# A change to a kernel

A Trainium2 kernel in raw Bass. Each change is traced through the code before it is run; then its result is given, and at the end why.

## The inputs

From the reference program:

~~~python
D_MODEL = 1024
BATCH = 1
SEQ = 256
DEPTH = 1
N_META = 16
NORM_EPS = 1e-5
GLA_HEADS = 4
GLA_KEY = D_MODEL // 2
GLA_VAL = D_MODEL
GLA_DK = GLA_KEY // GLA_HEADS
GLA_DV = GLA_VAL // GLA_HEADS
GLA_GATE_RANK = 16
GLA_GATE_NORM = 16.0
GLA_CHUNK = 64
RWKV_HEAD = 64
RWKV_WIDTH = D_MODEL
RWKV_HEADS = RWKV_WIDTH // RWKV_HEAD
RWKV_DECAY_RANK = 64
RWKV_A_RANK = 64
RWKV_GATE_RANK = 160
RWKV_GN_EPS = 64e-5
N_EXPERTS = 32
TOP_K = 4
D_EXPERT = D_MODEL
SWIGLU_LIMIT = 7.0
SWIGLU_ALPHA = 1.702
IN_SPLITS = (GLA_KEY, GLA_KEY, GLA_VAL, GLA_VAL, GLA_GATE_RANK,
             RWKV_WIDTH, RWKV_WIDTH, RWKV_WIDTH, RWKV_DECAY_RANK, RWKV_A_RANK, RWKV_GATE_RANK,
             D_MODEL, D_MODEL)
D_IN = sum(IN_SPLITS)
kernel_name = 'hybrid_gla_rwkv7_moe_block'
~~~

The reference program's inputs, by name, type and shape:

~~~text
x: float32 [1, 256, 1024]
meta_tokens: float32 [16, 1024]
norm_mix_g: float32 [1, 1024]
w_in: float32 [1, 1024, 8496]
w_gla_a2: float32 [1, 16, 512]
b_gla_a: float32 [1, 512]
gla_norm_g: float32 [1, 256]
w_gla_o: float32 [1, 1024, 1024]
mu_r: float32 [1, 1024]
mu_k: float32 [1, 1024]
mu_v: float32 [1, 1024]
mu_w: float32 [1, 64]
mu_a: float32 [1, 64]
mu_g: float32 [1, 160]
w_decay2: float32 [1, 64, 1024]
b_decay: float32 [1, 1024]
w_a2: float32 [1, 64, 1024]
b_a: float32 [1, 1024]
w_gate2: float32 [1, 160, 1024]
k_k: float32 [1, 1024]
k_a: float32 [1, 1024]
r_k: float32 [1, 16, 64]
ln_x_g: float32 [1, 1024]
ln_x_b: float32 [1, 1024]
w_rwkv_o: float32 [1, 1024, 1024]
w_out: float32 [1, 1024, 1024]
norm_ffn_g: float32 [1, 1024]
w_router: float32 [1, 1024, 32]
b_router: float32 [1, 32]
w_exp_gu: float32 [1, 32, 1024, 2048]
b_exp_gu: float32 [1, 32, 2048]
w_exp_down: float32 [1, 32, 1024, 1024]
b_exp_down: float32 [1, 32, 1024]
norm_final_g: float32 [1024]
~~~

## The kernel

This version passes the check below. Parts that the changes do not touch are left out, as marked.

~~~python
import concourse.bass as bass
from concourse import mybir
from contextlib import ExitStack
import numpy as np
P = 128
D = 1024
SEQ = 256
N_META = 16
T = SEQ + N_META
KC = D // P
CHUNK = 64
PAD = -N_META % CHUNK
NCHUNK = (T + PAD) // CHUNK
TP = NCHUNK * CHUNK
GH, GDK, GDV = 4, 128, 256
HEAD = 64
NORM_EPS = 1e-5
RWKV_GN_EPS = 64e-5
GATE_NORM = 16.0
DECAY_SCALE = float(np.exp(-0.5))
NE = 32
TOPK = 4
FE = 1024
LIMIT = 7.0
ALPHA = 1.702
SLOTS = 64
BLOCKS = SEQ // SLOTS
ITEMS = NE + SEQ * TOPK // SLOTS + 1
PIECE = 4096
RING = 6
TILE = 32
LEVELS = 5
PARAMS = {}
# ... lines 34 to 39 left out
NPARAM = _at
MU = PARAMS["mu_r"]
CONSTS = {}
# ... lines 43 to 47 left out
NCONST = _at
MOE_CONSTS = {}
# ... lines 50 to 53 left out
NMOE_CONST = _at
def constants():
# ... lines 56 to 66 left out
    slots = np.tile(np.arange(SLOTS)[None, :], (P, 2))
# ... lines 68 to 71 left out
def block_kernel(nc, A):
    f32, i32, u32 = mybir.dt.float32, mybir.dt.int32, mybir.dt.uint32
    ALU, ACT, AX = mybir.AluOpType, mybir.ActivationFunctionType, mybir.AxisListType
    ds = bass.ds
    with ExitStack() as ctx:
        ctx.enter_context(nc.allow_non_contiguous_dma("rows of a piece"))
        FLOATS = 53000
        arena = ctx.enter_context(nc.sbuf_tensor("arena", [P, FLOATS], f32))
        ps = ctx.enter_context(nc.psum_tensor("ps", [P, 8 * 512], f32))
        sems = {}
        def sem(name):
            if name not in sems:
                sems[name] = ctx.enter_context(nc.semaphore(name))
            return sems[name]
        def at(off, *shape):
            n = int(np.prod(shape))
            assert off + n <= FLOATS
            v = arena[:, off:off + n]
            if len(shape) == 2:
                v = v.rearrange("p (a b) -> p a b", a=shape[0])
            elif len(shape) == 3:
                v = v.rearrange("p (a b c) -> p a b c", a=shape[0], b=shape[1])
            return v
        def bank(b, *shape):
            n = int(np.prod(shape))
            v = ps[:, 512 * b:512 * b + n]
            if len(shape) == 2:
                v = v.rearrange("p (a b) -> p a b", a=shape[0])
            elif len(shape) == 3:
                v = v.rearrange("p (a b c) -> p a b c", a=shape[0], b=shape[1])
            return v
        used = [0]
        def take(n):
            used[0] += n
            return used[0] - n
# ... lines 107 to 121 left out
        def late(n):
            if isinstance(n, int) and n == NCHUNK:
                return at(o_late + 4 * SEQ // CHUNK * TP, 4 * SEQ // CHUNK, CHUNK)
            return late_rows[:, :, ds(CHUNK * n, CHUNK)]
        def in_rows(x):
            return x.rearrange("p u (b t) -> p u b t", t=CHUNK)
        def by_unit(n):
            return late(n).rearrange("p (u b) t -> p u b t", u=4)
        par = at(o_par, NPARAM)
        om = at(o_om, NPARAM - MU)
        def pcol(name, m=0, n=P):
            return par[0:n, PARAMS[name] + m:PARAMS[name] + m + 1]
        def omcol(name, m=0, n=P):
            c = PARAMS[name] - MU + m
            return om[0:n, c:c + 1]
        def const(name, n):
            return at(o_const + CONSTS[name], n)
        ident, ones, half_ones = const("ident", P), const("ones", P), const("half_ones", P)
# ... lines 140 to 146 left out
        def piece(j, n, w):
            return at(ring[j], n, w)
# ... lines 149 to 151 left out
        GA = slice(32, 48)
# ... lines 153 to 175 left out
        g_ffn = at(o_u, D)
        mused = [o_gv]
        def mtake(n):
            mused[0] += n
            assert mused[0] <= o_gv + 5 * KC * TP
            return mused[0] - n
# ... lines 182 to 184 left out
        b_dn = at(mtake(D), D)
        assert mused[0] <= o_ra
        mused[0] = o_ra
        u2 = at(mtake(2 * D), 2, D)
        b_gu = at(mtake(2 * FE), 2 * FE)
        assert mused[0] <= o_rr
        acc = at(mtake(2 * D), 2, D)
        g_fin = at(mtake(D), D)
        before = at(o_mc + MOE_CONSTS["before"], P)
        slot_ids = at(o_mc + MOE_CONSTS["slot_ids"], BLOCKS * 2 * SLOTS)
        row_id = at(o_mc + MOE_CONSTS["row_id"], 1)
        ids = at(o_mc + MOE_CONSTS["ids"], P)
        logits, chosen, comb, pos = (at(mtake(2 * NE), 2, NE) for _ in range(4))
        rs2 = at(mtake(2), 2)
# ... lines 199 to 201 left out
        probs, negmax, psums = at(mtake(8), 2, 4), at(mtake(2), 2), at(mtake(2), 2)
        one_hot, weighted = (at(mtake(2 * TOPK * NE), 2, TOPK, NE) for _ in range(2))
# ... lines 204 to 211 left out
        combT = at(mtake(2 * P), 2, P)
        sel = at(mtake(SLOTS), SLOTS)
        gat = at(mtake(2 * SLOTS), 2, SLOTS)
        scat = at(mtake(4 * SLOTS), 2, 2 * SLOTS)
        lused = [o_late]
        def ltake(n):
            lused[0] += n
            assert lused[0] <= o_late + 3 * KC * SEQ
            return lused[0] - n
        scatT = at(ltake(2 * P), 2, P)
        xg = at(ltake(512), 512)
        xT = at(ltake(512), 4, 2, SLOTS)
        h_gate, h_sig, h_up = (at(ltake(512), 512) for _ in range(3))
        actT = at(ltake(512), 4, 2, SLOTS)
        ye = at(ltake(512), 512)
# ... lines 227 to 229 left out
            def __init__(self, eng, name):
                self.eng, self.sem, self.base, self.n = eng, sem(name), 0, 0
            def done(self, ins):
                ins.then_inc(self.sem, 1)
                self.n += 1
            def wait(self):
                self.eng.wait_ge(self.sem, self.base + self.n)
            def link(self, ins):
                self.done(ins)
                self.wait()
            def enter(self, i, per):
                self.start, self.n, self.per = self.n, 0, per
                self.base = self.start + i * per
            def leave(self, trips):
                assert self.n == self.per, (self.n, self.per)
                self.base, self.n = 0, self.start + trips * self.per
        PRODUCTS = {"h_sumsq": 1, "small_projected": 2, "lora_projected": 8, "gate_projected": 4, "g_sumsq": 1, "y_sum": 1, "y_sumsq": 1, "bonus_sum": 1, "out_gate": 1, "logits": 1, "h2_sumsq": 1, "h2_turned": 2, "counted": 1, "items_spread": 1, "comb_turned": 1, "dn_bias": 1}
        def product(name, n=1):
            names = list(PRODUCTS)
            return sum(PRODUCTS[x] for x in names[:names.index(name)]) + n
        def credit(eng, *names):
            for name in names:
                eng.sem_inc(sem(name), 1)
        def after(eng, name, n):
            eng.wait_ge(sem(name), n + 1)
        def apart(eng, name):
            eng.sem_inc(sem(name), 1)
        block = ctx.enter_context(nc.Block())
        A_ = A
        @block.sync
        def _(sp):
# ... lines 261 to 275 left out
            with sp.Fori(1, KC // 2) as i:
                for odd, j, first in ((0, 0, 1), (1, 3, 0)):
                    sp.wait_ge(sem(f"slot{j}_free"), first + i)
                    sp.dma_start(piece(j, KC, 384), A_["w_rwkv"][ds(2 * i + odd, 1)].rearrange("a p k n -> (a p) k n")
                                 ).then_inc(sem(f"slot{j}"), 16)
# ... lines 281 to 290 left out
            FREE = {0: 8, 1: 5, 2: 5, 3: 7, 4: 0, 5: 0}
            def first_load(j):
                if FREE[j]:
                    sp.wait_ge(sem(f"slot{j}_free"), FREE[j])
                if j < 4:
                    src = A_["w_gu"][0, 256 * j:256 * j + 256, :].rearrange("(k p) n -> p k n", p=P)
                    sp.dma_start(piece(j, 2, 2048), src).then_inc(sem(f"slot{j}"), 16)
                else:
                    src = A_["w_dn"][0, 512 * (j - 4):512 * (j - 4) + 512, :].rearrange("(k p) n -> p k n", p=P)
                    sp.dma_start(piece(j, 4, 1024), src).then_inc(sem(f"slot{j}"), 16)
# ... lines 301 to 309 left out
            sp.wait_ge(sem("items_ready"), 1)
# ... lines 311 to 326 left out
        def _(pe):
            mm, tr = nc.tensor.matmul, nc.tensor.transpose
            credit(pe, "act_turned")
            def project(dst, lhs, rhs):
                for k in range(KC):
                    last = mm(dst, lhs(k), rhs(k), start=(k == 0), stop=(k == KC - 1))
                return last
            pe.wait_ge(sem("params_loaded"), 32)
            pe.wait_ge(sem("h_squared"), 1)
            project(bank(0, T), lambda k: ones, lambda k: rv_sq[:, k, :]).then_inc(sem("product"), 1)
# ... lines 337 to 341 left out
            last.then_inc(sem("product"), 1)
            project(bank(2, T), lambda k: small[:, k, 128:256], lambda k: uT[:, k, :]).then_inc(sem("product"), 1)
# ... lines 344 to 352 left out
                   ).then_inc(sem("product"), 1)
# ... lines 354 to 357 left out
                   ).then_inc(sem("product"), 1)
# ... lines 359 to 402 left out
            def fill(u):
                late_half(NCHUNK, 2, 2, 2 * u)
                late_half(NCHUNK, 2, 2, 2 * u + 1)
            def chunk_products(n, sn, c, sc, piece_at=None):
                prep, turn = n is not None, c is not None
                def since(name, k):
                    if not (isinstance(k, int) and k == 0):
                        pe.wait_ge(sem(name), k)
                def turned(b, src):
                    for m, h in pairs:
                        last = mm(bank(b, KC, CHUNK)[h, m, :], src[h, m, :], half_ident[h, :], start=True, stop=True)
                    last.then_inc(sem("turned"), 1)
                def level(l, second):
                    if second:
                        pe.wait_ge(sem("prod_ready"), LEVELS * n + l)
                    else:
                        pe.wait_ge(sem("inv_ready"), LEVELS * n + l)
                    apart(pe, "pe_passed")
                    for m, q in tiles:
                        if second:
                            last = mm(bank(5, KC, TILE)[q, m, :], prod[q, m, :], tileT[q, m, :], start=True, stop=True)
                        else:
                            last = mm(bank(4, KC, TILE)[q, m, :], low_at[q, l - 1, m, :], tile[q, m, :], start=True, stop=True)
                    last.then_inc(sem("step_product" if second else "level_product"), 1)
# ... lines 427 to 444 left out
                    last.then_inc(sem("product"), 1)
# ... lines 446 to 564 left out
            def by_head(src, name):
                for m in range(KC):
                    last = mm(bank(4, KC, SEQ)[:, m, :], half_ones, src[:, m, :], start=True, stop=True)
                last.then_inc(sem("product"), 1)
            def out_unit(odd, u, b0, src):
                w = piece(3 * odd, KC, 512)
                return project(bank(b0, 4, SEQ)[:, u, :], lambda k: w[:, k, P * u:P * u + P], lambda k: src[:, k, real])
# ... lines 572 to 595 left out
            last.then_inc(sem("product"), 1)
# ... lines 597 to 606 left out
                    logits_.then_inc(sem("product"), 1)
# ... lines 608 to 613 left out
                    squares.then_inc(sem("product"), 1)
            for n, (src, ready) in ((1, (ra, "r_branch")), (2, (rr, "mixed"))):
                pe.wait_ge(sem(ready), 1)
                for odd, j, first in ((0, 0, 6), (1, 3, 5)):
                    pe.wait_ge(sem(f"slot{j}"), 16 * (first + n))
                    for u in range(4):
                        last = out_unit(odd, u, (0, 4, 0)[n] + 2 * odd, src)
# ... lines 621 to 628 left out
                last.then_inc(sem("product"), 1)
# ... lines 630 to 633 left out
            mm(bank(4, 3, NE)[:, 2, :], ones, chosen[:, 0, :], start=True, stop=False)
            mm(bank(4, 3, NE)[:, 2, :], ones, chosen[:, 1, :], start=False, stop=True).then_inc(sem("product"), 1)
            def gather(n):
                pe.wait_ge(sem("gather_ready"), n)
                for blk in range(2):
                    for half in range(2):
                        last = mm(bank(2, 512)[64 * half:64 * half + 64, :], gat[:, blk, :],
                                  u2[:, blk, 512 * half:512 * half + 512], start=(blk == 0), stop=(blk == 1))
                last.then_inc(sem("gathered"), 1)
            def turn_x(n):
                pe.wait_ge(sem("xg_ready"), n)
                for q in range(4):
                    last = tr(bank(3, 4, P)[:, q, :], xg[:, P * q:P * q + P], ident)
                last.then_inc(sem("x_turned"), 1)
            def scatter():
                for blk in range(2):
                    for half in range(2):
                        h = slice(64 * half, 64 * half + 64)
                        last = mm(bank(4 + 2 * blk + half, 512), scatT[h, blk, :], ye[h, :], start=True, stop=True)
                last.then_inc(sem("scattered"), 1)
            pe.wait_ge(sem("u2_ready"), 2)
            pe.wait_ge(sem("h2_kept"), 2)
            gather(1)
            turn_x(1)
            pe.wait_ge(sem("extra_items"), 1)
            mm(bank(0, 2, P)[:, 0, :], bc_e, ident, start=True, stop=True)
            mm(bank(0, 2, P)[:, 1, :], bc_b, ident, start=True, stop=True).then_inc(sem("product"), 1)
            pe.wait_ge(sem("comb_ready"), 1)
            for blk in range(2):
                last = tr(bank(1, 2, P)[0:NE, blk, :], comb[:, blk, :], ident)
            last.then_inc(sem("product"), 1)
            pe.wait_ge(sem("combT_ready"), 1)
            pe.wait_ge(sem("moe_loaded"), 48)
            for blk in range(2):
                for half in range(2):
                    last = mm(bank(4 + 2 * blk + half, 512), combT[0:NE, blk, :], b_dn[0:NE, 512 * half:512 * half + 512],
                              start=True, stop=True)
            last.then_inc(sem("product"), 1)
            pe.wait_ge(sem("loop_buffers"), 1)
            n_items = pe.value_load(nitems.bitcast(i32)[0:1, 0:1], min_val=NE, max_val=ITEMS)
            with pe.Fori(0, n_items) as w:
                pe.wait_ge(sem("x_ready"), w + 1)
                pe.wait_ge(sem("select_ready"), w + 1)
                after(pe, "act_ready", w)
                for b in range(2):
                    for half in range(2):
                        mm(bank(b, 512)[64 * half:64 * half + 64, :], sel, b_gu[:, FE * b + 512 * half:FE * b + 512 * half + 512],
                           start=True, stop=False)
                for k in range(KC):
                    j, first = k // 2, (8, 5, 5, 7)[k // 2]
                    if k % 2 == 0:
                        pe.wait_ge(sem(f"slot{j}"), 16 * w + 16 * (first + 1))
                    wk = piece(j, 2, 2048)
                    for b in range(2):
                        for half in range(2):
                            last = mm(bank(b, 512)[64 * half:64 * half + 64, :], xT[:, k % 4, k // 4, :],
                                      wk[:, k % 2, FE * b + 512 * half:FE * b + 512 * half + 512],
                                      start=False, stop=(k == KC - 1))
                    if k % 2:
                        last.then_inc(sem(f"slot{j}_free"), 1)
                after(pe, "ye_ready", w)
                after(pe, "scatT_ready", w)
                after(pe, "acc_added", w)
                scatter()
                gather(w + 2)
                turn_x(w + 2)
                after(pe, "acc_added", w + 1)
                for blk in range(2):
                    last = tr(bank(4, 2, P)[:, blk, :], scat[:, blk, :], ident)
                last.then_inc(sem("scat_turned"), 1)
                after(pe, "act_ready", w + 1)
# ... lines 705 to 716 left out
                                  wk[:, k % 4, 512 * half:512 * half + 512], start=(k == 0), stop=(k == KC - 1))
                    if k % 4 == 3:
                        last.then_inc(sem(f"slot{j}_free"), 1)
            after(pe, "ye_ready", n_items)
            after(pe, "scatT_ready", n_items)
            after(pe, "acc_added", n_items)
            scatter()
        @block.scalar
        def _(act):
            own = Own(act, "act_own")
# ... lines 727 to 731 left out
            f(eps[:, 3:4], eps[:, 0:1], ACT.Sqrt)
            act.wait_ge(sem("product"), product("h_sumsq", 1))
            f(rs1, bank(0, T), ACT.Sqrt, scale=1.0 / D, bias=eps[:, 0:1]).then_inc(sem("h_std"), 1)
            act.wait_ge(sem("one_minus"), 1)
            smalls = ((waT, 128, "mu_wa", 0), (sg[:, 0, :], 128, "mu_g", 0), (sg[:, 1, :], 32, "mu_g", 1))
            for n, (dst, rows, mu, m) in enumerate(smalls):
                if n < 2:
                    act.wait_ge(sem("product"), product("small_projected", n + 1))
                else:
                    act.wait_ge(sem("slot0_free"), 1)
                f(dst[0:rows, :], bank(1 + n, T)[0:rows, :], ACT.Copy, scale=omcol(mu, m, rows)).then_inc(sem("small_part"), 1)
                if n == 0:
                    act.wait_ge(sem("small_evacuated"), 1)
                    f(waT[0:64, :], waT[0:64, :], ACT.Tanh).then_inc(sem("wa_ready"), 1)
            f(gaT[GA, :], bank(3, T)[GA, :], ACT.Copy).then_inc(sem("ga_ready"), 1)
            act.wait_ge(sem("small_evacuated"), 3)
            own.done(f(sg[:, 0, :], sg[:, 0, :], ACT.Sigmoid))
            own.done(f(sg[0:32, 1, :], sg[0:32, 1, :], ACT.Sigmoid))
            act.wait_ge(sem("pads_cleared"), 1)
            for m in range(KC):
                act.wait_ge(sem("product"), product("lora_projected", m + 1))
                b = 4 + 2 * (m % 2)
                f(ra[:, m, PAD:], bank(b, T), ACT.Sigmoid, bias=pcol("b_decay", m)).then_inc(sem("lora_evacuated"), 1)
                f(rb[:, m, PAD:], bank(b + 1, T), ACT.Sigmoid, bias=pcol("b_a", m)).then_inc(sem("lora_evacuated"), 1)
            for h in range(GH):
                act.wait_ge(sem("product"), product("gate_projected", h + 1))
                f(g_abs[:, h, :], bank(h, T), ACT.Abs, bias=pcol("b_gla_a", h)).then_inc(sem("gate_read"), 1)
            act.wait_ge(sem("gate_read"), GH)
# ... lines 760 to 804 left out
                def copy(dst, src, needed, k, ready):
                    act.wait_ge(sem(needed), k)
                    apart(act, "act_passed")
                    f(dst, src, ACT.Copy).then_inc(sem(ready), 1)
                def keep_late(n, b):
                    f(late(n)[:, 8 * b:8 * b + 8, :], bank(b, 8, CHUNK), ACT.Copy).then_inc(sem("late_evacuated"), 1)
# ... lines 811 to 825 left out
                    act.wait_ge(sem("product"), product("g_sumsq", 1))
# ... lines 827 to 864 left out
            act.wait_ge(sem("slot2_free"), 5)
            f(late(NCHUNK)[:, 8:16, :], bank(1, 8, CHUNK), ACT.Copy).then_inc(sem("late_evacuated"), 1)
            act.wait_ge(sem("state_ready"), NCHUNK)
            act.dma_start(w_gate2[:, 0, :], A_["w_gate2"][0:128, :]).then_inc(sem("gate2_loaded"), 16)
# ... lines 869 to 873 left out
            f(late(3), late(3), ACT.Sigmoid).then_inc(sem("gates_ready"), 1)
            act.wait_ge(sem("product"), product("y_sumsq", 1))
            f(rk[:, :, real], bank(4, KC, SEQ), ACT.Sqrt, scale=1.0 / HEAD, bias=eps[:, 1:2]).then_inc(sem("y_std"), 1)
            act.dma_start(hT[:, :, :], A_["hT"]).then_inc(sem("h_loaded"), 16)
            f(late(4), late(4), ACT.Sigmoid)
# ... lines 879 to 884 left out
            act.dma_start(w_r[:, :, :], A_["w_router"]).then_inc(sem("router_loaded"), 16)
            act.dma_start(b_r, A_["b_router"].broadcast_to((P, NE))).then_inc(sem("router_loaded"), 16)
            act.dma_start(at(o_mc, NMOE_CONST), A_["moe_consts"]).then_inc(sem("router_loaded"), 16)
            act.dma_start(b_dn[0:NE, :], A_["b_dn"]).then_inc(sem("moe_loaded"), 16)
            act.wait_ge(sem("slot2_free"), 5)
            act.dma_start(g_ffn, A_["norm_ffn_g"].broadcast_to((P, D))).then_inc(sem("g_ffn_loaded"), 16)
            act.wait_ge(sem("b_gu_cleared"), 1)
            act.dma_start(b_gu[0:NE, :], A_["b_gu"]).then_inc(sem("moe_loaded"), 16)
            for half in range(2):
                us = slice(4 * half, 4 * half + 4)
                act.wait_ge(sem("h2_ready"), half + 1)
                f(rv[:, us, real], h2T[:, us, :], ACT.Square).then_inc(sem("h2_squared"), 1)
            act.wait_ge(sem("product"), product("h2_sumsq", 1))
            f(rs2, bank(6, 2, 512)[:, :, 0:1].rearrange("p a b -> p (a b)"), ACT.Sqrt, scale=1.0 / D, bias=eps[:, 0:1]
              ).then_inc(sem("h2_std"), 1)
            act.wait_ge(sem("product"), product("h2_sumsq", 1))
            act.dma_start(g_fin[:, :], A_["norm_final_g"].broadcast_to((P, D))).then_inc(sem("moe_loaded"), 16)
            act.wait_ge(sem("h2_rstd"), 1)
            for blk in range(2):
                act.wait_ge(sem("product"), product("h2_turned", blk + 1))
                f(u2[:, blk, :], bank(2 * blk, D), ACT.Copy, scale=rs2[:, blk:blk + 1]).then_inc(sem("u2_scaled"), 1)
            for blk in range(2):
                f(acc[:, blk, :], bank(2 * blk, D), ACT.Copy).then_inc(sem("h2_kept"), 1)
            act.wait_ge(sem("top_ready"), 1)
            for blk in range(2):
# ... lines 910 to 912 left out
                ins.then_inc(sem("probs_ready"), 1)
            def keep_x(n):
                act.wait_ge(sem("gathered"), n)
                f(xg, bank(2, 512), ACT.Copy).then_inc(sem("xg_ready"), 1)
                act.wait_ge(sem("x_turned"), n)
                f(xT.rearrange("p a b c -> p (a b c)"), bank(3, 512), ACT.Copy).then_inc(sem("x_ready"), 1)
            keep_x(1)
            act.wait_ge(sem("product"), product("comb_turned", 1))
            f(combT[0:NE, :, :], bank(1, 2, P)[0:NE, :, :], ACT.Copy).then_inc(sem("combT_ready"), 1)
            act.wait_ge(sem("items_ready"), 1)
            n_items = act.value_load(nitems.bitcast(i32)[0:1, 0:1], min_val=NE, max_val=ITEMS)
            with act.Fori(0, n_items) as w:
                act.wait_ge(sem("gate_clamped"), w + 1)
                f(h_sig, h_gate, ACT.Sigmoid, scale=ALPHA).then_inc(sem("gate_sigmoid"), 1)
                keep_x(w + 2)
                act.wait_ge(sem("scat_turned"), w + 1)
                f(scatT.rearrange("p a b -> p (a b)"), bank(4, 2 * P), ACT.Copy).then_inc(sem("scatT_ready"), 1)
                after(act, "act_turned", w + 1)
                f(actT.rearrange("p a b c -> p (a b c)"), bank(2, 512), ACT.Copy).then_inc(sem("actT_ready"), 1)
                act.wait_ge(sem("slot5_free"), w + 1)
                f(ye, bank(3, 512), ACT.Copy).then_inc(sem("ye_ready"), 1)
            after(act, "acc_added", n_items + 1)
            for blk in range(2):
                own.done(f(fin[:, blk, :], acc[:, blk, :], ACT.Square, accum_out=fss[:, blk:blk + 1]))
            own.wait()
            f(frs, fss, ACT.Sqrt, scale=1.0 / D, bias=eps[:, 0:1]).then_inc(sem("final_std"), 1)
        @block.vector
        def _(dve):
            v = nc.vector
            own = Own(dve, "dve_own")
            link, done = own.link, own.done
            credit(dve, "gla_qk_evacuated", "rkv_evacuated", "act_ready")
            done(v.memset(eps[:, 0:1], NORM_EPS))
            done(v.memset(eps[:, 1:2], RWKV_GN_EPS))
            own.wait()
# ... lines 948 to 974 left out
            def chunks_of(x, n):
                return x.rearrange("p n (c t) -> p (n c) t", t=CHUNK)
            def spread(x, n):
                return chunks_of(x, n)[:, :, CHUNK // 2 - 1:CHUNK // 2].broadcast_to((P, n * NCHUNK, CHUNK))
            def boundary(dst, x, n):
                by = x.rearrange("p n (c t) -> p n c t", t=CHUNK)
                link(v.tensor_tensor(dst.rearrange("p n (c o) -> p n c o", o=1), by[:, :, :, CHUNK - 1:CHUNK],
                                     by[:, :, :, CHUNK // 2 - 1:CHUNK // 2], ALU.subtract))
                link(v.tensor_tensor(dst[:, :, 0:NCHUNK - 1].rearrange("p n (c o) -> p n c o", o=1),
                                     dst[:, :, 0:NCHUNK - 1].rearrange("p n (c o) -> p n c o", o=1),
                                     by[:, :, 1:, CHUNK // 2 - 1:CHUNK // 2], ALU.add))
# ... lines 986 to 1008 left out
                    v.tensor_tensor(k, bank(4 * odd + 1, T), k, ALU.mult).then_inc(sem("gla_qk_evacuated"), 1)
# ... lines 1010 to 1042 left out
                    v.scalar_tensor_tensor(row(ra), row(ra), -1.0, rn, ALU.mult, ALU.mult).then_inc(sem("rkv_evacuated"), 1)
# ... lines 1044 to 1052 left out
            def over_units(x):
                return x.broadcast_to((P, KC, TILE))
# ... lines 1055 to 1096 left out
            def double(n, l):
                dve.wait_ge(sem("step_product"), LEVELS * n + l)
                link(v.tensor_tensor(tileT, bank(5, KC, TILE), tileT, ALU.add))
                v.transpose(tile.rearrange("p a b -> p (a b)"), tileT.rearrange("p a b -> p (a b)")
                            ).then_inc(sem("inv_ready"), 1)
# ... lines 1102 to 1131 left out
            dve.wait_ge(sem("product"), product("y_sum", 1))
# ... lines 1133 to 1138 left out
            dve.wait_ge(sem("product"), product("bonus_sum", 1))
# ... lines 1140 to 1143 left out
            dve.wait_ge(sem("product"), product("out_gate", 1))
# ... lines 1145 to 1161 left out
            g_cols = par[:, PARAMS["norm_ffn_g"]:PARAMS["norm_ffn_g"] + KC].rearrange("p (k n) -> p k n", n=1)
            v.tensor_tensor(w_r, w_r, g_cols.broadcast_to((P, KC, NE)), ALU.mult).then_inc(sem("w_r_scaled"), 1)
            dve.wait_ge(sem("h_loaded"), 32)
            for odd, j, first in ((0, 0, 8), (1, 3, 7)):
                us = slice(4 * odd, 4 * odd + 4)
                dve.wait_ge(sem(f"slot{j}_free"), first)
                v.tensor_tensor(h2T[:, us, :], bank(2 * odd, 4, SEQ), h2T[:, us, :], ALU.add).then_inc(sem("h2_ready"), 1)
            for x in (h_up, h_gate, scatT, ye, item_b[:, 0:NE]):
                done(v.memset(x, 0.0))
            done(v.tensor_copy(item_e[:, 0:NE], ids[:, 0:NE]))
            dve.wait_ge(sem("h2_std"), 1)
            v.reciprocal(rs2, rs2).then_inc(sem("h2_rstd"), 1)
            dve.wait_ge(sem("h2_rstd"), 1)
            dve.wait_ge(sem("product"), product("logits", 1))
            for blk in range(2):
                done(v.scalar_tensor_tensor(logits[:, blk, :], bank(4 + blk, NE), rs2[:, blk:blk + 1], b_r, ALU.mult, ALU.add))
# ... lines 1178 to 1193 left out
            link(v.tensor_tensor(weighted[:, :, 0:2, :], one_hot[:, :, 0:2, :], one_hot[:, :, 2:4, :], ALU.add))
            v.tensor_tensor(chosen.rearrange("p a (b e) -> p a b e", b=1), weighted[:, :, 0:1, :], weighted[:, :, 1:2, :],
                            ALU.add).then_inc(sem("chosen_ready"), 1)
            dve.wait_ge(sem("chosen_ready"), 1)
            dve.wait_ge(sem("product"), product("counted", 1))
            link(v.scalar_tensor_tensor(pos, bank(4, 3, NE)[:, 0:2, :], 1.0, chosen, ALU.add, ALU.mult))
            done(v.tensor_scalar(pos, pos, -1.0, None, ALU.add))
            link(v.tensor_copy(count, bank(4, 3, NE)[:, 2, :]))
            for blk in range(2):
                ins = v.tensor_scalar(gat[:, blk, :], slot_ids[:, 0:SLOTS], pos[:, blk, 0:1], None, ALU.is_equal)
                if blk == 0:
                    done(ins)
            ins.then_inc(sem("gather_ready"), 1)
            link(v.tensor_scalar(extra, count, float(SLOTS), None, ALU.is_gt))
            for b in range(2, BLOCKS):
# ... lines 1209 to 1218 left out
            link(v.tensor_scalar(bc_e, ones, item_eb[:, 0:1], None, ALU.mult))
            v.tensor_scalar(bc_b, ones, item_eb[:, 1:2], None, ALU.mult).then_inc(sem("extra_items"), 1)
            link(v.tensor_scalar(nitems[:, 1:2], ends[:, NE - 1:NE], float(NE), None, ALU.add))
            done(v.tensor_copy(nitems.bitcast(i32)[:, 0:1], nitems[:, 1:2]))
            dve.wait_ge(sem("product"), product("items_spread", 1))
            done(v.tensor_copy(item_e[:, NE:], bank(0, 2, P)[:, 0, :]))
            link(v.tensor_scalar(item_b[:, NE:], bank(0, 2, P)[:, 1, :], float(2 * SLOTS), None, ALU.mult))
            link(v.tensor_copy(item_ei.bitcast(i32), item_e))
            v.tensor_copy(item_bi.bitcast(i32), item_b).then_inc(sem("items_ready"), 1)
            dve.wait_ge(sem("probs_ready"), 2)
            link(v.reciprocal(psums, psums))
            for blk in range(2):
                done(v.tensor_scalar(probs[:, blk, :], probs[:, blk, :], psums[:, blk:blk + 1], None, ALU.mult))
# ... lines 1232 to 1237 left out
            v.tensor_tensor(comb.rearrange("p a (b e) -> p a b e", b=1), one_hot[:, :, 0:1, :], one_hot[:, :, 1:2, :],
                            ALU.add).then_inc(sem("comb_ready"), 1)
            dve.wait_ge(sem("comb_ready"), 1)
            dve.wait_ge(sem("items_ready"), 1)
            def item(w):
                e = dve.value_load(item_ei.bitcast(i32)[0:1, ds(w, 1)], min_val=0, max_val=NE - 1)
                first = dve.value_load(item_bi.bitcast(i32)[0:1, ds(w, 1)], min_val=0, max_val=(BLOCKS - 1) * 2 * SLOTS)
                return e, first
            def select_tokens(e, first):
                for blk in range(2):
                    ins = v.tensor_scalar(gat[:, blk, :], slot_ids[:, ds(first, SLOTS)], pos[:, blk, ds(e, 1)], None,
                                          ALU.is_equal)
                ins.then_inc(sem("gather_ready"), 1)
            def select_results(w, e, first):
                for blk in range(2):
                    v.tensor_scalar(scat[:, blk, :], slot_ids[:, ds(first, 2 * SLOTS)], pos[:, blk, ds(e, 1)],
                                    comb[:, blk, ds(e, 1)], ALU.is_equal, ALU.mult)
                v.tensor_scalar(sel, row_id[:, 0:1].broadcast_to((P, SLOTS)), item_e[:, ds(w, 1)], None, ALU.is_equal
                                ).then_inc(sem("select_ready"), 1)
            e, first = item(0)
            select_results(0, e, first)
            v.memset(h_sig[:, 0:1], 0.0).then_inc(sem("loop_buffers"), 1)
            dve.wait_ge(sem("product"), product("dn_bias", 1))
            dve.wait_ge(sem("h2_kept"), 2)
            v.tensor_tensor(acc.rearrange("p a d -> p (a d)"), bank(4, 2 * D), acc.rearrange("p a d -> p (a d)"), ALU.add
                            ).then_inc(sem("acc_added"), 1)
            dve.wait_ge(sem("acc_added"), 1)
            n_items = dve.value_load(nitems.bitcast(i32)[0:1, 0:1], min_val=NE, max_val=ITEMS)
            def add_scattered(n):
                dve.wait_ge(sem("scattered"), n)
                for q in range(4):
                    part = acc.rearrange("p a (h d) -> p (a h) d", h=2)[:, q, :]
                    ins = v.tensor_tensor(part, bank(4 + q, 512), part, ALU.add)
                ins.then_inc(sem("acc_added"), 1)
            with dve.Fori(0, n_items) as w:
                own.enter(w, 2)
# ... lines 1274 to 1283 left out
                after(dve, "gate_sigmoid", w + 1)
                v.tensor_tensor(h_up, h_up, h_sig, ALU.mult).then_inc(sem("act_ready"), 1)
                add_scattered(w + 1)
                dve.wait_ge(sem("scat_turned"), w + 1)
                select_results(w + 1, e, first)
            own.leave(0)
            add_scattered(n_items + 1)
            dve.wait_ge(sem("final_std"), 1)
# ... lines 1292 to 1297 left out
        def _(pool):
            g = nc.gpsimd
            pool.wait_ge(sem("factors_done"), 1)
            def chunk_extras(n):
                cols = ds(CHUNK * n, CHUNK)
                if not isinstance(n, int):
                    pool.wait_ge(sem("g_increment"), n)
                g.tensor_copy(g_v, gv[:, :, cols])
                g.tensor_copy(g_k, gk[:, :, cols])
                g.tensor_copy(g_q, gq[:, :, cols]).then_inc(sem("staged_pool"), 1)
                pool.wait_ge(sem("low_ready"), n + 1)
                for l in range(1, LEVELS):
                    ins = g.tensor_tensor(low_at[:, l - 1, :, :], low, levels[:, l:l + 1, :].broadcast_to((P, KC, TILE)),
                                          ALU.mult)
                ins.then_inc(sem("level_ready"), 1)
                pool.wait_ge(sem("g_scores_read"), n + 1)
                apart(pool, "pool_passed")
                g.affine_select(out=g_a[0:64, :, :], in_=g_a[0:64, :, :], compare_op=ALU.is_ge, fill=0.0, base=0,
                                pattern=[[0, GH], [1, CHUNK]], channel_multiplier=-1).then_inc(sem("g_a_ready"), 1)
            chunk_extras(0)
            with pool.Fori(1, NCHUNK) as n:
                chunk_extras(n)
            pool.wait_ge(sem("g_ffn_loaded"), 16)
            for blk in range(2):
                pool.wait_ge(sem("u2_scaled"), blk + 1)
                g.tensor_tensor(u2[:, blk, :], u2[:, blk, :], g_ffn, ALU.mult).then_inc(sem("u2_ready"), 1)
def kernel(**inputs):
    import concourse.bacc as _bacc
    from concourse import mybir as _mybir
    from concourse.bass_utils import run_bass_kernel_spmd as _run
    x = {k: np.asarray(v) for k, v in inputs.items()}
    f = {k: (v[0] if k not in ("x", "meta_tokens", "norm_final_g") else v) for k, v in x.items()}
    def kmajor(w):
        return np.ascontiguousarray(w.reshape(KC, P, -1).transpose(1, 0, 2))
    w_in = f["w_in"]
    names = ("gq", "gk", "gv", "gr", "ga", "rr", "rk", "rv", "rw", "ra", "rg", "gate_gla", "gate_rwkv")
    sizes = (512, 512, 1024, 1024, 16, 1024, 1024, 1024, 64, 64, 160, 1024, 1024)
    ends = np.cumsum(sizes)
    W = {n: w_in[:, e - s:e] for n, s, e in zip(names, sizes, ends)}
    def units(v):
        v = np.asarray(v).reshape(-1)
        if v.size % P:
            v = np.concatenate([v, np.zeros(-v.size % P, v.dtype)])
        return v.reshape(-1, P).T
    consts, moe_consts = constants()
    mid = [W[n][:, 512 * j:512 * j + 512] for n in ("gr", "gate_gla", "gate_rwkv") for j in range(2)]
    mid += [f[n][:, 512 * j:512 * j + 512] for n in ("w_gla_o", "w_rwkv_o", "w_out") for j in range(2)]
    f["mu_wa"] = np.concatenate([f["mu_w"], f["mu_a"]], -1)
    arrays = {
        "hT": kmajor(np.concatenate([x["meta_tokens"], x["x"][0]], 0).T),
        "consts": consts,
        "moe_consts": moe_consts,
        "params": np.ascontiguousarray(np.concatenate([units(f[n]) for n in PARAMS], 1)),
        "w_small": kmajor(np.concatenate([W[n] for n in ("rw", "ra", "rg", "ga")], 1)),
        "w_gla_a2": f["w_gla_a2"], "w_wa2": np.concatenate([f["w_decay2"], f["w_a2"]], 0), "w_gate2": f["w_gate2"],
        "w_gla": np.stack([kmajor(np.concatenate([W["gq"][:, P * h:P * h + P], W["gk"][:, P * h:P * h + P],
                                                  W["gv"][:, GDV * h:GDV * h + GDV]], 1)) for h in range(GH)]),
        "w_rwkv": np.stack([kmajor(np.concatenate([W[n][:, P * m:P * m + P] for n in ("rk", "rr", "rv")], 1))
                            for m in range(KC)]),
        "w_mid": np.stack([kmajor(w) for w in mid]),
        "w_router": kmajor(f["w_router"]),
        "b_router": f["b_router"].reshape(1, NE),
        "norm_ffn_g": f["norm_ffn_g"].reshape(1, D),
        "w_gu": f["w_exp_gu"], "b_gu": f["b_exp_gu"], "w_dn": f["w_exp_down"], "b_dn": f["b_exp_down"],
        "norm_final_g": f["norm_final_g"].reshape(1, D),
    }
    nc = _bacc.Bacc("TRN2", target_bir_lowering=False, num_devices=1)
    ins, aps = {}, {}
    for name, a in arrays.items():
        a = np.ascontiguousarray(a)
        ins[f"in_{name}"] = a
        aps[name] = nc.dram_tensor(f"in_{name}", a.shape, _mybir.dt.from_np(a.dtype), kind="ExternalInput").ap()
    aps["out"] = nc.dram_tensor("out_0", (SEQ, D), _mybir.dt.float32, kind="ExternalOutput").ap()
    block_kernel(nc, aps)
    r = _run(nc, [ins], core_ids=[0])
    return r.results[0]["out_0"].reshape(1, SEQ, D)
~~~

## The check

Each version is built for the chip and then run in the instruction-level simulator with its race detector on. The run must end, and the outputs must be finite and agree with the reference within bounds. A version can fail by a data race, a semaphore race, a deadlock, NaN or inf, wrong values, a read of memory that it has not written, or a refusal by the build. The simulator fills memory that was never written with NaN and refuses most reads of bytes that still belong to an earlier tile.

## Change 1, to the kernel above

~~~diff
--- before.py
+++ after.py
@@ -243,7 +243,7 @@
             def leave(self, trips):
                 assert self.n == self.per, (self.n, self.per)
                 self.base, self.n = 0, self.start + trips * self.per
-        PRODUCTS = {"h_sumsq": 1, "small_projected": 2, "lora_projected": 8, "gate_projected": 4, "g_sumsq": 1, "y_sum": 1, "y_sumsq": 1, "bonus_sum": 1, "out_gate": 1, "logits": 1, "h2_sumsq": 1, "h2_turned": 2, "counted": 1, "items_spread": 1, "comb_turned": 1, "dn_bias": 1}
+        PRODUCTS = {"h_sumsq": 1, "small_projected": 2, "lora_projected": 8, "gate_projected": 4, "g_sumsq": 1, "y_sum": 1, "y_sumsq": 1, "bonus_sum": 1, "out_gate": 1, "logits": 1, "h2_sumsq": 1, "h2_turned": 2, "counted": 1, "items_spread": 1}
         def product(name, n=1):
             names = list(PRODUCTS)
             return sum(PRODUCTS[x] for x in names[:names.index(name)]) + n
@@ -645,40 +645,33 @@
                 for q in range(4):
                     last = tr(bank(3, 4, P)[:, q, :], xg[:, P * q:P * q + P], ident)
                 last.then_inc(sem("x_turned"), 1)
-            def scatter():
+            def scatter(biases=False):
                 for blk in range(2):
                     for half in range(2):
                         h = slice(64 * half, 64 * half + 64)
-                        last = mm(bank(4 + 2 * blk + half, 512), scatT[h, blk, :], ye[h, :], start=True, stop=True)
+                        last = mm(bank(4 + 2 * blk + half, 512), scatT[h, blk, :], ye[h, :], start=True, stop=not biases)
+                if biases:
+                    pe.wait_ge(sem("combT_ready"), 1)
+                    for blk in range(2):
+                        for half in range(2):
+                            last = mm(bank(4 + 2 * blk + half, 512), combT[0:NE, blk, :],
+                                      b_dn[0:NE, 512 * half:512 * half + 512], start=False, stop=True)
                 last.then_inc(sem("scattered"), 1)
-            pe.wait_ge(sem("u2_ready"), 2)
+            pe.wait_ge(sem("u2_ready"), 1)
+            pe.wait_ge(sem("u2_ready_dve"), 1)
+            pe.wait_ge(sem("h2_kept"), 1)
+            gather(1)
+            pe.wait_ge(sem("extra_items"), 1)
             pe.wait_ge(sem("h2_kept"), 2)
-            gather(1)
-            turn_x(1)
-            pe.wait_ge(sem("extra_items"), 1)
             mm(bank(0, 2, P)[:, 0, :], bc_e, ident, start=True, stop=True)
             mm(bank(0, 2, P)[:, 1, :], bc_b, ident, start=True, stop=True).then_inc(sem("product"), 1)
-            pe.wait_ge(sem("comb_ready"), 1)
-            for blk in range(2):
-                last = tr(bank(1, 2, P)[0:NE, blk, :], comb[:, blk, :], ident)
-            last.then_inc(sem("product"), 1)
-            pe.wait_ge(sem("combT_ready"), 1)
+            turn_x(1)
             pe.wait_ge(sem("moe_loaded"), 48)
-            for blk in range(2):
-                for half in range(2):
-                    last = mm(bank(4 + 2 * blk + half, 512), combT[0:NE, blk, :], b_dn[0:NE, 512 * half:512 * half + 512],
-                              start=True, stop=True)
-            last.then_inc(sem("product"), 1)
             pe.wait_ge(sem("loop_buffers"), 1)
             n_items = pe.value_load(nitems.bitcast(i32)[0:1, 0:1], min_val=NE, max_val=ITEMS)
             with pe.Fori(0, n_items) as w:
                 pe.wait_ge(sem("x_ready"), w + 1)
-                pe.wait_ge(sem("select_ready"), w + 1)
                 after(pe, "act_ready", w)
-                for b in range(2):
-                    for half in range(2):
-                        mm(bank(b, 512)[64 * half:64 * half + 64, :], sel, b_gu[:, FE * b + 512 * half:FE * b + 512 * half + 512],
-                           start=True, stop=False)
                 for k in range(KC):
                     j, first = k // 2, (8, 5, 5, 7)[k // 2]
                     if k % 2 == 0:
@@ -688,9 +681,15 @@
                         for half in range(2):
                             last = mm(bank(b, 512)[64 * half:64 * half + 64, :], xT[:, k % 4, k // 4, :],
                                       wk[:, k % 2, FE * b + 512 * half:FE * b + 512 * half + 512],
-                                      start=False, stop=(k == KC - 1))
+                                      start=(k == 0), stop=(k == KC - 1))
                     if k % 2:
                         last.then_inc(sem(f"slot{j}_free"), 1)
+                    if k == 1:
+                        pe.wait_ge(sem("select_ready"), w + 1)
+                        for b in range(2):
+                            for half in range(2):
+                                mm(bank(b, 512)[64 * half:64 * half + 64, :], sel,
+                                   b_gu[:, FE * b + 512 * half:FE * b + 512 * half + 512], start=False, stop=False)
                 after(pe, "ye_ready", w)
                 after(pe, "scatT_ready", w)
                 after(pe, "acc_added", w)
@@ -698,6 +697,7 @@
                 gather(w + 2)
                 turn_x(w + 2)
                 after(pe, "acc_added", w + 1)
+                pe.wait_ge(sem("scat_ready"), w + 1)
                 for blk in range(2):
                     last = tr(bank(4, 2, P)[:, blk, :], scat[:, blk, :], ident)
                 last.then_inc(sem("scat_turned"), 1)
@@ -717,10 +717,14 @@
                                   wk[:, k % 4, 512 * half:512 * half + 512], start=(k == 0), stop=(k == KC - 1))
                     if k % 4 == 3:
                         last.then_inc(sem(f"slot{j}_free"), 1)
+            after(pe, "act_ready", n_items)
+            for blk in range(2):
+                last = tr(bank(1, 2, P)[0:NE, blk, :], comb[:, blk, :], ident)
+            last.then_inc(sem("comb_turned"), 1)
             after(pe, "ye_ready", n_items)
             after(pe, "scatT_ready", n_items)
             after(pe, "acc_added", n_items)
-            scatter()
+            scatter(biases=True)
         @block.scalar
         def _(act):
             own = Own(act, "act_own")
@@ -900,10 +904,10 @@
             act.wait_ge(sem("product"), product("h2_sumsq", 1))
             act.dma_start(g_fin[:, :], A_["norm_final_g"].broadcast_to((P, D))).then_inc(sem("moe_loaded"), 16)
             act.wait_ge(sem("h2_rstd"), 1)
-            for blk in range(2):
-                act.wait_ge(sem("product"), product("h2_turned", blk + 1))
-                f(u2[:, blk, :], bank(2 * blk, D), ACT.Copy, scale=rs2[:, blk:blk + 1]).then_inc(sem("u2_scaled"), 1)
-            for blk in range(2):
+            act.wait_ge(sem("product"), product("h2_turned", 1))
+            f(u2[:, 0, :], bank(0, D), ACT.Copy, scale=rs2[:, 0:1]).then_inc(sem("u2_scaled"), 1)
+            act.wait_ge(sem("product"), product("h2_turned", 2))
+            for blk in (1, 0):
                 f(acc[:, blk, :], bank(2 * blk, D), ACT.Copy).then_inc(sem("h2_kept"), 1)
             act.wait_ge(sem("top_ready"), 1)
             for blk in range(2):
@@ -917,8 +921,6 @@
                 act.wait_ge(sem("x_turned"), n)
                 f(xT.rearrange("p a b c -> p (a b c)"), bank(3, 512), ACT.Copy).then_inc(sem("x_ready"), 1)
             keep_x(1)
-            act.wait_ge(sem("product"), product("comb_turned", 1))
-            f(combT[0:NE, :, :], bank(1, 2, P)[0:NE, :, :], ACT.Copy).then_inc(sem("combT_ready"), 1)
             act.wait_ge(sem("items_ready"), 1)
             n_items = act.value_load(nitems.bitcast(i32)[0:1, 0:1], min_val=NE, max_val=ITEMS)
             with act.Fori(0, n_items) as w:
@@ -931,6 +933,8 @@
                 f(actT.rearrange("p a b c -> p (a b c)"), bank(2, 512), ACT.Copy).then_inc(sem("actT_ready"), 1)
                 act.wait_ge(sem("slot5_free"), w + 1)
                 f(ye, bank(3, 512), ACT.Copy).then_inc(sem("ye_ready"), 1)
+            act.wait_ge(sem("comb_turned"), 1)
+            f(combT[0:NE, :, :], bank(1, 2, P)[0:NE, :, :], ACT.Copy).then_inc(sem("combT_ready"), 1)
             after(act, "acc_added", n_items + 1)
             for blk in range(2):
                 own.done(f(fin[:, blk, :], acc[:, blk, :], ACT.Square, accum_out=fss[:, blk:blk + 1]))
@@ -941,7 +945,7 @@
             v = nc.vector
             own = Own(dve, "dve_own")
             link, done = own.link, own.done
-            credit(dve, "gla_qk_evacuated", "rkv_evacuated", "act_ready")
+            credit(dve, "gla_qk_evacuated", "rkv_evacuated", "act_ready", "acc_added")
             done(v.memset(eps[:, 0:1], NORM_EPS))
             done(v.memset(eps[:, 1:2], RWKV_GN_EPS))
             own.wait()
@@ -1194,6 +1198,9 @@
             link(v.tensor_tensor(weighted[:, :, 0:2, :], one_hot[:, :, 0:2, :], one_hot[:, :, 2:4, :], ALU.add))
             v.tensor_tensor(chosen.rearrange("p a (b e) -> p a b e", b=1), weighted[:, :, 0:1, :], weighted[:, :, 1:2, :],
                             ALU.add).then_inc(sem("chosen_ready"), 1)
+            dve.wait_ge(sem("product"), product("h2_turned", 2))
+            dve.wait_ge(sem("g_ffn_loaded"), 16)
+            v.scalar_tensor_tensor(u2[:, 1, :], bank(2, D), rs2[:, 1:2], g_ffn, ALU.mult, ALU.mult).then_inc(sem("u2_ready_dve"), 1)
             dve.wait_ge(sem("chosen_ready"), 1)
             dve.wait_ge(sem("product"), product("counted", 1))
             link(v.scalar_tensor_tensor(pos, bank(4, 3, NE)[:, 0:2, :], 1.0, chosen, ALU.add, ALU.mult))
@@ -1225,20 +1232,6 @@
             link(v.tensor_scalar(item_b[:, NE:], bank(0, 2, P)[:, 1, :], float(2 * SLOTS), None, ALU.mult))
             link(v.tensor_copy(item_ei.bitcast(i32), item_e))
             v.tensor_copy(item_bi.bitcast(i32), item_b).then_inc(sem("items_ready"), 1)
-            dve.wait_ge(sem("probs_ready"), 2)
-            link(v.reciprocal(psums, psums))
-            for blk in range(2):
-                done(v.tensor_scalar(probs[:, blk, :], probs[:, blk, :], psums[:, blk:blk + 1], None, ALU.mult))
-            own.wait()
-            for blk in range(2):
-                for k in range(TOPK):
-                    done(v.tensor_scalar(weighted[:, blk, k, :], one_hot[:, blk, k, :], probs[:, blk, k:k + 1], None, ALU.mult))
-            own.wait()
-            link(v.tensor_tensor(one_hot[:, :, 0:2, :], weighted[:, :, 0:2, :], weighted[:, :, 2:4, :], ALU.add))
-            v.tensor_tensor(comb.rearrange("p a (b e) -> p a b e", b=1), one_hot[:, :, 0:1, :], one_hot[:, :, 1:2, :],
-                            ALU.add).then_inc(sem("comb_ready"), 1)
-            dve.wait_ge(sem("comb_ready"), 1)
-            dve.wait_ge(sem("items_ready"), 1)
             def item(w):
                 e = dve.value_load(item_ei.bitcast(i32)[0:1, ds(w, 1)], min_val=0, max_val=NE - 1)
                 first = dve.value_load(item_bi.bitcast(i32)[0:1, ds(w, 1)], min_val=0, max_val=(BLOCKS - 1) * 2 * SLOTS)
@@ -1248,20 +1241,33 @@
                     ins = v.tensor_scalar(gat[:, blk, :], slot_ids[:, ds(first, SLOTS)], pos[:, blk, ds(e, 1)], None,
                                           ALU.is_equal)
                 ins.then_inc(sem("gather_ready"), 1)
-            def select_results(w, e, first):
-                for blk in range(2):
-                    v.tensor_scalar(scat[:, blk, :], slot_ids[:, ds(first, 2 * SLOTS)], pos[:, blk, ds(e, 1)],
-                                    comb[:, blk, ds(e, 1)], ALU.is_equal, ALU.mult)
+            def select_row(w):
                 v.tensor_scalar(sel, row_id[:, 0:1].broadcast_to((P, SLOTS)), item_e[:, ds(w, 1)], None, ALU.is_equal
                                 ).then_inc(sem("select_ready"), 1)
+            def select_results(e, first):
+                for blk in range(2):
+                    ins = v.tensor_scalar(scat[:, blk, :], slot_ids[:, ds(first, 2 * SLOTS)], pos[:, blk, ds(e, 1)],
+                                          comb[:, blk, ds(e, 1)], ALU.is_equal, ALU.mult)
+                ins.then_inc(sem("scat_ready"), 1)
+            dve.wait_ge(sem("items_ready"), 1)
+            select_row(0)
+            v.memset(h_sig[:, 0:1], 0.0).then_inc(sem("loop_buffers"), 1)
+            dve.wait_ge(sem("probs_ready"), 2)
+            link(v.reciprocal(psums, psums))
+            for blk in range(2):
+                done(v.tensor_scalar(probs[:, blk, :], probs[:, blk, :], psums[:, blk:blk + 1], None, ALU.mult))
+            own.wait()
+            for blk in range(2):
+                for k in range(TOPK):
+                    done(v.tensor_scalar(weighted[:, blk, k, :], one_hot[:, blk, k, :], probs[:, blk, k:k + 1], None, ALU.mult))
+            own.wait()
+            link(v.tensor_tensor(one_hot[:, :, 0:2, :], weighted[:, :, 0:2, :], weighted[:, :, 2:4, :], ALU.add))
+            v.tensor_tensor(comb.rearrange("p a (b e) -> p a b e", b=1), one_hot[:, :, 0:1, :], one_hot[:, :, 1:2, :],
+                            ALU.add).then_inc(sem("comb_ready"), 1)
+            dve.wait_ge(sem("comb_ready"), 1)
             e, first = item(0)
-            select_results(0, e, first)
-            v.memset(h_sig[:, 0:1], 0.0).then_inc(sem("loop_buffers"), 1)
-            dve.wait_ge(sem("product"), product("dn_bias", 1))
+            select_results(e, first)
             dve.wait_ge(sem("h2_kept"), 2)
-            v.tensor_tensor(acc.rearrange("p a d -> p (a d)"), bank(4, 2 * D), acc.rearrange("p a d -> p (a d)"), ALU.add
-                            ).then_inc(sem("acc_added"), 1)
-            dve.wait_ge(sem("acc_added"), 1)
             n_items = dve.value_load(nitems.bitcast(i32)[0:1, 0:1], min_val=NE, max_val=ITEMS)
             def add_scattered(n):
                 dve.wait_ge(sem("scattered"), n)
@@ -1285,7 +1291,8 @@
                 v.tensor_tensor(h_up, h_up, h_sig, ALU.mult).then_inc(sem("act_ready"), 1)
                 add_scattered(w + 1)
                 dve.wait_ge(sem("scat_turned"), w + 1)
-                select_results(w + 1, e, first)
+                select_row(w + 1)
+                select_results(e, first)
             own.leave(0)
             add_scattered(n_items + 1)
             dve.wait_ge(sem("final_std"), 1)
@@ -1318,9 +1325,8 @@
             with pool.Fori(1, NCHUNK) as n:
                 chunk_extras(n)
             pool.wait_ge(sem("g_ffn_loaded"), 16)
-            for blk in range(2):
-                pool.wait_ge(sem("u2_scaled"), blk + 1)
-                g.tensor_tensor(u2[:, blk, :], u2[:, blk, :], g_ffn, ALU.mult).then_inc(sem("u2_ready"), 1)
+            pool.wait_ge(sem("u2_scaled"), 1)
+            g.tensor_tensor(u2[:, 0, :], u2[:, 0, :], g_ffn, ALU.mult).then_inc(sem("u2_ready"), 1)
 def kernel(**inputs):
     import concourse.bacc as _bacc
     from concourse import mybir as _mybir
~~~

### Trace

1. Hunks in order.
 - `PRODUCTS` loses `comb_turned` and `dn_bias`.
 - `scatter` gains `biases`, which adds combT/b_dn products to banks 4-7.
 - PE prologue: new waits `u2_ready` 1, `u2_ready_dve` 1, `h2_kept` 1 then 2. The item spread moves before `turn_x(1)`, and the comb transposes and dn_bias products leave.
 - PE loop: the `sel` bias moves behind k=1, `start=(k == 0)`, and there is a new `scat_ready` wait.
 - PE tail: comb goes to bank 1, increment `comb_turned`, then `scatter(biases=True)`.
 - ACT: `u2[:, 1, :]` is dropped, acc is copied in order 1, 0, and the combT copy moves behind the loop.
 - DVE: credit for `acc_added`, new `u2[:, 1, :]` from `bank(2, D)`, comb built later, `select_row`/`select_results` split, initial acc add removed.
 - Pool: only block 0 of u2.

2. Product counts. The removed names are the last two, so `product("items_spread", 1)` and all earlier sums keep their values. PE drops exactly the two matching increments. Closed.

3. `acc_added`. The credit gives 1 where the removed bias add gave 1. Trip 0 waits 1 and then, after `add_scattered(1)`, 2. Trip 5 waits 6, then 7. With 32 items the tail waits 33; the last add makes 34, and ACT waits n_items + 2 = 34. The counts agree.

4. Can trip 0 now overwrite banks 4-7 before their old readers finish? DVE reads logits from banks 4 and 5, and pos/count from bank 4, before `gather_ready` 1, and the `link` waits cover all earlier `done` increments. `gather(1)` waits for `gather_ready` 1. ACT's read of banks 6-7 precedes `h2_std`, which DVE waits for. The memsets of `scatT` and `ye` are covered by the same own waits. Trip 0 therefore scatters zeros, and the add to acc sits behind `h2_kept` 2. That closes it.

5. Final bias sum. `scatT` products open each of banks 4-7 with `start=True, stop=False`; the combT products follow with `start=False`. Both cover 128 output partitions and 512 columns, so the bits are set and the second adds. Total: h2 + scattered results + comb·b_dn, as before. `moe_loaded` 48 was waited for earlier. For banks 5 and 7 the row tile changes from 64 to 0. The Trainium skill warns about different row tiles in one bank. Here bank 5's bias queues behind bank 4's on the same rows, and likewise bank 7's bias behind those. The bias products use 32 rows against the scatter products' 64, so the same bank's pair is not of one tiling mode. No fault is established.

6. Who makes comb and combT visible? DVE waits for `comb_ready` 1, computes scat, then increments `scat_ready`. PE waits for `scat_ready` w+1 every trip, so its tail read of comb is ordered. Bank 1 is free once `act_ready` reaches n_items+1: the credit plus n_items increments. ACT waits for `comb_turned` 1, copies, and increments `combT_ready`; PE waits for it before the bias products. ACT's own loop depends on no tail scatter, so no cycle forms.

7. Loop handshakes. `select_ready` is 1 from `select_row(0)`; trip w-1 supplies w+1 for trip w. `scat_ready` starts at 1 and gains one per trip. At trip 0 both are 1; at trip 10 both need 11; at trip 31 both need 32. DVE rewrites sel and scat only after `scat_turned` w+1, which follows both PE uses. `e, first` inside the loop are assigned in unprinted lines.

8. Bias inside the gate/up group. At k=0, `start=True` clears partitions 0-63 for half 0 and 64-127 for half 1, so neither clears the other. The sel products after k=1 add with `start=False`, and k=2 to 7 continue. The values are unchanged. Banks 0 and 1 at trip 0 are guarded by `h2_kept` 2 and `loop_buffers` 1, the latter after DVE's bank 0 read. Sound.

9. Is `nitems` ready when `loop_buffers` arrives earlier? `done(v.tensor_copy(nitems...))` is followed by links before `items_ready`, and DVE waits for that before `select_row(0)`. The row and item bytes are ready too.

10. New u2 operand. `bank(2, D)` is the only PSUM tensor input; `g_ffn` is SBUF, and `rs2[:, 1:2]` is a finished pointer scalar. DVE waits for `h2_turned` 2 and `g_ffn_loaded` 16. Legal, and PE reads u2 only behind `u2_ready` and `u2_ready_dve`.

11. Who else touches banks 2 and 3 at that point? ACT now runs:
`act.wait_ge(sem("product"), product("h2_turned", 2))`
`for blk in (1, 0): f(acc[:, blk, :], bank(2 * blk, D), ACT.Copy)`
Its first copy reads columns 1024-2047, banks 2 and 3, all 128 partitions. DVE waits for the same product count and reads the same `bank(2, D)`. Does some semaphore order them? DVE waits for `h2_kept` 2 only much later; ACT's next DVE-dependent wait is `top_ready`, after both copies. `chosen_ready` is DVE's own, and `h2_rstd` precedes both accesses. Nothing puts ACT's read before DVE's or the reverse.

12. Is read against read harmless? The PSUM page of the Trainium skill says ScalarE and VectorE reads of one bank and quadrant at once raise `PSUM_COLLISION` and mostly return wrong data. The old code had ACT alone read banks 2 and 3, for u2 and then acc, so the overlap is new. DVE has top-k work to do first, so whether the accesses actually coincide depends on timing; missing order does not.

13. `gather(1)` writes bank 2 only after `h2_kept` 1 (the block 1 copy) and `u2_ready_dve`, so PE is safe against both readers. `turn_x(1)` in bank 3 is covered by the same waits. Only the reader pair stays open.

14. Weighing: counts, visibility, accumulation and liveness close. The unordered ACT/DVE accesses of banks 2 and 3 remain and are the first expected failure, as a bank conflict. The doubt is whether the detector reports two readers. Forecast: a race report at the new `scalar_tensor_tensor` against the acc block 1 copy.

Verdict before the run: it fails with a data race (chance of passing: 45 in 100).

### Result

The version failed with a data race.

~~~text
PsumBankConflict: PSUM bank conflict (core 0): DVE READ(ps) and the earlier Activation READ(ps) both use PSUM bank 2, partitions 0-31, and nothing orders them: the earlier instruction is Activation instruction #222 and engine DVE is only synchronized with Activation instructions through #219.
Prior Instruction I-3493 : ACT Activation wait:S[product]>=24 out=[dt.float32@arena_set+42752:[[53000, 128], [1, 1024]]] in=[dt.float32@ps_set+1024:[[4096, 128], [1, 1024]], 0, 1, 0] func=ActivationFunctionType.Copy  update:S[h2_kept]++1
Current Instruction I-4277 : DVE TensorScalarPtr wait:S[g_ffn_loaded]>=16 out=[dt.float32@arena_set+38656:[[53000, 128], [1, 1024]]] in=[dt.float32@ps_set+1024:[[4096, 128], [1, 1024]], dt.float32@arena_set+45057:[[53000, 128], [1, 1]], dt.float32@arena_set+26752:[[53000, 128], [1, 1024]]] op0=AluOpType.mult reverse0=False op1=AluOpType.mult reverse1=False apply_transpose=False is_tensor_scalar_addr=False is_scalar_tensor_tensor=True is_tensor_tensor_scan=False negate_second_output=False  update:S[u2_ready_dve]++1
~~~

## Trying a fix

Steps 11 and 12 found this fault. ACT I-3493, the block 1 copy for `h2_kept`, and DVE I-4277, which updates `u2_ready_dve`, both read `ps_set+1024`, from bank 2 on; DVE knows Activation only through #219, not #222. The DVE read must wait for `h2_kept` 1, that copy's increment.

~~~diff
--- before.py
+++ after.py
@@ -1200,4 +1200,5 @@
                             ALU.add).then_inc(sem("chosen_ready"), 1)
             dve.wait_ge(sem("product"), product("h2_turned", 2))
+            dve.wait_ge(sem("h2_kept"), 1)
             dve.wait_ge(sem("g_ffn_loaded"), 16)
             v.scalar_tensor_tensor(u2[:, 1, :], bank(2, D), rs2[:, 1:2], g_ffn, ALU.mult, ALU.mult).then_inc(sem("u2_ready_dve"), 1)
~~~

Since ACT copies block 1 first, `h2_kept` 1 marks the end of its reads of banks 2 and 3, and its second copy touches only banks 0 and 1. No cycle arises: ACT needs nothing from DVE between `h2_rstd` and `top_ready`. The second increment follows the counted one on ACT, and no count changes. The remaining risk is a fault hidden behind this one, such as in the tail's bias products or in left-out lines; a pass is likelier. Chance of passing: 82 in 100.

The patched version passed the check.

The run confirms that the wait for `h2_kept` 1 orders the two reads; the patched version was not run on a chip. It cures the fault and gives up only the overlap of the copy with the DVE product. "The DVE read must wait for `h2_kept` 1" is too strong: ACT could instead wait for `u2_ready_dve` 1 before its block 1 copy. The printed lines show no cycle in that order, but it also rests on left-out DVE lines.

## Why change 1 failed

The deciding rule is in the PSUM page of the Trainium skill: ScalarE and VectorE may not access one bank and quadrant at once, and two reads count. Before the change ACT's own queue ordered both reads, the u2 scaling and the acc copy. If the reads overlap on a chip, the error is raised and data mostly comes back wrong. DVE's routing work in front may keep them apart in time.

The trace in hindsight. Step 11 decided it, and step 12 supplied the rule. The first result settles the detector doubt in step 14: it does report two readers. Recounted, `acc_added` 33 at the tail and 34 for ACT with 32 items, and `select_ready` and `scat_ready` 11 at trip 10, hold. Step 5 rested partly on how the bias products queue, and step 7 left the loop's `e, first` to left-out lines. The patched version keeps both places and passed the simulator, which settles nothing about row tiles on a chip.

To carry over. When a PSUM access moves from one engine to another, list every access, read or write, that other engines make to the same bank and quadrants, and find an order through semaphores, direct or by a chain, for each pair. Waiting for the same producer count does not by itself order two reads with each other. If the repair relies on one count of a semaphore, check which event that count stands for.
